# A change to a kernel

A Trainium2 kernel in Tile. Each change is traced through the code before it is run; then its result is given, and at the end why.

## The inputs

From the reference program:

~~~python
D_MODEL = 1024
BATCH = 1
SEQ = 512
DEPTH = 2
HEAD_DIM = 64
BLOCK = 128
A_HEADS = 8
A_KV_HEADS = 2
WINDOW = 128
B_HEADS = 8
FOX_BIAS_INIT = 3.0
C_HEADS = 8
IDX_HEADS = 4
IDX_DIM = 64
DSA_TOPK_MAX = 256
D_HEADS = 8
MLA_Q_RANK = 256
MLA_KV_RANK = 128
MLA_NOPE = 64
MLA_ROPE = 32
MLA_V = 64
ROPE_THETA = 10000.0
N_EXPERTS = 16
N_GROUPS = 4
EXPERTS_PER_GROUP = N_EXPERTS // N_GROUPS
TOPK_GROUPS = 1
TOPK_EXPERTS = 2
D_FF_EXPERT = 512
LN_EPS = 1e-5
RMS_EPS = 1e-6
ALPHA = (2 * DEPTH) ** 0.25
BETA = (8 * DEPTH) ** -0.25
N_EVEN = (DEPTH + 1) // 2
N_ODD = DEPTH // 2
MIX_WIDTH = A_HEADS * HEAD_DIM + B_HEADS * HEAD_DIM
EVEN_SIZES = (A_HEADS * HEAD_DIM, A_KV_HEADS * HEAD_DIM, A_KV_HEADS * HEAD_DIM,
              B_HEADS * HEAD_DIM, B_HEADS * HEAD_DIM, B_HEADS * HEAD_DIM, B_HEADS)
EVEN_VALUE_SLOTS = (2, 5)
ODD_VALUE_SLOTS = (2,)
kernel_name = 'hybrid_swa_fox_dsa_mla_grouped_moe_deepnorm'
_drawn_inputs = setup_inputs
def setup_inputs(seed: int = 0) -> dict:
    key = jax.random.key(seed)
    ks = jax.random.split(key, 20)
    nrm = lambda k, shape, scale: jax.random.normal(k, shape, jnp.float32) * scale
    even_in, odd_in = sum(EVEN_SIZES), sum(ODD_SIZES)
    ukv_scale = jnp.tile(jnp.concatenate([jnp.ones((MLA_NOPE,), jnp.float32),
                                          jnp.full((MLA_V,), BETA, jnp.float32)]), D_HEADS)
    return {
        'x': nrm(ks[0], (BATCH, SEQ, D_MODEL), 1.0),
        'even_w_in': nrm(ks[1], (N_EVEN, D_MODEL, even_in), D_MODEL ** -0.5) * _col_scale(EVEN_SIZES, EVEN_VALUE_SLOTS),
        'even_b_f': FOX_BIAS_INIT + nrm(ks[2], (N_EVEN, B_HEADS), 0.1),
        'even_sinks': nrm(ks[3], (N_EVEN, A_HEADS), 1.0),
        'odd_w_in': nrm(ks[4], (N_ODD, D_MODEL, odd_in), D_MODEL ** -0.5) * _col_scale(ODD_SIZES, ODD_VALUE_SLOTS),
        'odd_q_norm': 1.0 + nrm(ks[5], (N_ODD, MLA_Q_RANK), 0.02),
        'odd_kv_norm': 1.0 + nrm(ks[6], (N_ODD, MLA_KV_RANK), 0.02),
        'odd_w_uq': nrm(ks[7], (N_ODD, MLA_Q_RANK, D_HEADS * (MLA_NOPE + MLA_ROPE)), MLA_Q_RANK ** -0.5),
        'odd_w_ukv': nrm(ks[8], (N_ODD, MLA_KV_RANK, D_HEADS * (MLA_NOPE + MLA_V)), MLA_KV_RANK ** -0.5) * ukv_scale,
        'w_o': nrm(ks[9], (DEPTH, MIX_WIDTH, D_MODEL), MIX_WIDTH ** -0.5 * BETA),
        'ln_g': 1.0 + nrm(ks[10], (DEPTH, 2, D_MODEL), 0.02),
        'ln_b': nrm(ks[11], (DEPTH, 2, D_MODEL), 0.02),
        'router_w': nrm(ks[12], (D_MODEL, N_EXPERTS), D_MODEL ** -0.5),
        'router_b': nrm(ks[13], (N_EXPERTS,), 0.01),
        'moe_w_gate': nrm(ks[14], (DEPTH, N_EXPERTS, D_MODEL, D_FF_EXPERT), D_MODEL ** -0.5),
        'moe_w_up': nrm(ks[15], (DEPTH, N_EXPERTS, D_MODEL, D_FF_EXPERT), D_MODEL ** -0.5 * BETA),
        'moe_w_down': nrm(ks[16], (DEPTH, N_EXPERTS, D_FF_EXPERT, D_MODEL), D_FF_EXPERT ** -0.5 * BETA),
    }
def setup_inputs(seed=0):
    import zlib
    import numpy as np
    out = dict(_drawn_inputs(seed))
    spreads = {}
    factors = {'even_b_f': 56.952,
     'even_sinks': 5.367,
     'odd_q_norm': 8.0,
     'odd_kv_norm': 8.0,
     'odd_w_uq': 2.9}
    for name, (base, spread) in spreads.items():
        noise = np.random.default_rng([zlib.crc32(name.encode()), seed]).standard_normal(out[name].shape)
        drawn = base * np.exp(spread * noise) if base else spread * noise
        out[name] = jnp.asarray(drawn.astype(out[name].dtype))
    for name, factor in factors.items():
        out[name] = (out[name] * factor).astype(out[name].dtype)
    return out
~~~

## The kernel

This version passes the check below. Parts that the changes do not touch are left out, as marked.

~~~python
from contextlib import ExitStack, nullcontext
import numpy as np
import concourse.bass as bass
import concourse.tile as tile
from concourse import mybir
from concourse._compat import with_exitstack
F32 = mybir.dt.float32
F32R = mybir.dt.float32r
F16 = mybir.dt.float16
BF16 = mybir.dt.bfloat16
I32 = mybir.dt.int32
U32 = mybir.dt.uint32
# ... lines 13 to 17 left out
D = 1024
S = 512
NT = 4
KD = 8
HD = 64
NE = 16
FF = 512
ALPHA = 4.0 ** 0.25
LN_EPS = 1e-5
# ... lines 27 to 29 left out
CAP = 96
OOB = 2048.0
PS_A, PS_S, PS_T, PS_O = 2, 3, 2, 1
RING = 5
AHEAD = (2, 3, 4, 0, 1, 5, 6, 8, 9, 10, 12, 13, 7, 14, 11, 15)
LN1_DVE = (0, 0, 1024, 1024)
# ... lines 36 to 44 stand in the diff
    half = 16
    inv = np.float32(10000.0) ** (-np.arange(half, dtype=np.float32) / np.float32(half))
    ang = np.arange(S, dtype=np.float32)[:, None] * inv[None, :].astype(np.float32)
    return np.ascontiguousarray(
        np.concatenate([np.cos(ang), np.sin(ang)], axis=1).astype(np.float32))
@with_exitstack
def trunk_kernel(ctx: ExitStack, tc, x_in, even_w_in, even_b_f, even_sinks, odd_w_in,
                 odd_q_norm, odd_kv_norm, odd_w_uq, odd_w_ukv, w_o, ln_g, ln_b, router_w,
                 router_b, moe_w_gate, moe_w_up, moe_w_down, rope_cs, out):
    nc = tc.nc
    V, A, G, T = nc.vector, nc.scalar, nc.gpsimd, nc.tensor
    const = ctx.enter_context(tc.tile_pool(name="const", bufs=1))
    dram = ctx.enter_context(tc.tile_pool(name="dram", bufs=1, space=DRAM))
    ps = ctx.enter_context(tc.tile_pool(name="ps", bufs=1, space=PSUM))
    hl = ctx.enter_context(tc.tile_pool(name="hl", bufs=4))
    wp = ctx.enter_context(tc.tile_pool(name="wp", bufs=3))
    sm = ctx.enter_context(tc.tile_pool(name="sm", bufs=2))
    xo = ctx.enter_context(tc.tile_pool(name="xo", bufs=1))
    class Rows:
        def __init__(self, tag, dt=F32R):
            self.t = [xo.tile([128, 4, S], dt, name=f"{tag}{j}", tag=f"{tag}{j}") for j in range(2)]
# ... lines 66 to 69 left out
    def ps_s():
        return ps.tile([128, 512], F32, name="ps_s", tag="s", bufs=PS_S)
    def ps_o():
        return ps.tile([128, 512], F32, name="ps_o", tag="o", bufs=PS_O)
# ... lines 74 to 79 left out
    V.tensor_scalar(ident, jp, 0.0, None, op0=ALU.is_equal)
    tri = const.tile([128, 128], F32, name="tri")
    V.tensor_scalar(tri, jp, 0.0, None, op0=ALU.is_ge)
    tri16 = const.tile([128, 128], F16, name="tri16")
    V.tensor_scalar(tri16, jp, 0.0, None, op0=ALU.is_gt)
# ... lines 85 to 93 left out
    V.tensor_scalar(trib, jp, 0.0, NEG, op0=ALU.is_gt, op1=ALU.mult)
    idb = const.tile([128, 128], BF16, name="idb")
    V.tensor_scalar(idb, jp, 0.0, None, op0=ALU.is_equal)
# ... lines 97 to 99 left out
    V.tensor_tensor(out=wbias, in0=wbias, in1=ndist[:, 256:512], op=ALU.add)
# ... lines 101 to 118 left out
    def spread(dst, src):
        nc.gpsimd.dma_start(dst[0:1, :], src.unsqueeze(0))
        G.partition_broadcast(dst, dst[0:1, :], channels=128)
# ... lines 122 to 124 left out
    in_order = [False]
    def first(ins):
        return tc.keep_in_program_order(ins) if in_order[0] else ins
    def wload(pieces, a, b, push=False):
        t = wp.tile([128, 2048], F32, name="wraw", tag="w")
        v = t[:, :a * b].rearrange("p (a b) -> p a b", a=a)
        for dst, src in pieces(v):
            with tc.issue_after(hold[0].ins) if hold[0] else nullcontext():
                last = nc.sync.dma_start(dst, src)
        if push:
            hold[0] = last
        return v
# ... lines 137 to 146 left out
    def ksplit(w, n, eng=V):
        rows = []
        for u in range(w.shape[1] // n):
            h, l = unit(w[:, u * n:(u + 1) * n, :], eng[u] if isinstance(eng, list) else eng)
            rows += [(h[:, j, :], l[:, j, :]) for j in range(n)]
        return rows
    def mm3(o, lh, ll, rh, rl, first, last):
        T.matmul(o, lh, rh, start=first, stop=False)
        T.matmul(o, lh, rl, start=False, stop=False)
        T.matmul(o, ll, rh, start=False, stop=last)
    def split_to(hdst, ldst, src):
        first(A.copy(hdst, src))
        first(V.tensor_tensor(out=ldst, in0=src, in1=hdst.bitcast(F32), op=ALU.subtract))
    def rsqrt(var, eps, n, pin=lambda ins: ins):
        def new(nm, dt=F32, bufs=2):
            return sm.tile([128, NT], dt, name=nm, bufs=bufs)[:, 0:n]
        def square(r, v):
            c = new("rs_c")
            if n == 1:
                pin(V.scalar_tensor_tensor(out=c, in0=r, scalar=v, in1=r, op0=ALU.mult, op1=ALU.mult))
            else:
                pin(V.tensor_tensor(out=c, in0=r, in1=r, op=ALU.mult))
                pin(V.tensor_tensor(out=c, in0=c, in1=v, op=ALU.mult))
            return c
        v, h, q, p, r, o = new("rs_v"), new("rs_h"), new("rs_q", I32), new("rs_p"), new("rs_r"), new("rs_o", F32, 8)
        pin(V.tensor_scalar(v, var, eps, None, op0=ALU.add))
        pin(V.tensor_scalar(q, v.bitcast(I32), -0.5, float(0x5F3759DF), op0=ALU.mult, op1=ALU.add))
        pin(V.tensor_scalar(h, v, -0.5 * 0.375 ** 3, None, op0=ALU.mult))
        q = q.bitcast(F32)
        c = square(q, v)
        pin(V.scalar_tensor_tensor(out=p, in0=c, scalar=-10.0 / 3, in1=c, op0=ALU.add, op1=ALU.mult))
        pin(V.scalar_tensor_tensor(out=r, in0=p, scalar=5.0, in1=q, op0=ALU.add, op1=ALU.mult))
        c = square(r, h)
        pin(V.scalar_tensor_tensor(out=o, in0=c, scalar=1.5 * 0.375, in1=r, op0=ALU.add, op1=ALU.mult))
        return o
    def ln_stats(sts):
        n = len(sts)
        mv = sm.tile([128, n, 2], F32, name="mv", tag=f"mv{n}")
        for j, st in enumerate(sts):
            V.bn_aggr(mv[:, j, :], st)
        return mv, rsqrt(mv[:, :, 1], LN_EPS, n)
    def ln_apply(y, mu, rs, gb, bb):
        V.scalar_tensor_tensor(out=y, in0=y, scalar=mu, in1=gb, op0=ALU.subtract, op1=ALU.mult)
        V.scalar_tensor_tensor(out=y, in0=y, scalar=rs, in1=bb, op0=ALU.mult, op1=ALU.add)
    def minus(mu, rs):
        nm = sm.tile([128, 1], F32, name="nmr", bufs=4)
        V.scalar_tensor_tensor(out=nm, in0=mu, scalar=-1.0, in1=rs, op0=ALU.mult, op1=ALU.mult)
        return nm
    def affine(x, gb, bb, nv):
        for e, cs in ((G, slice(0, D - nv)), (V, slice(D - nv, D))):
            if cs.start < cs.stop:
                e.tensor_tensor(out=x[:, cs], in0=x[:, cs], in1=gb[:, cs], op=ALU.mult)
                e.tensor_tensor(out=x[:, cs], in0=x[:, cs], in1=bb[:, cs], op=ALU.add)
    xr = [None] * NT
    def new_xr(j, nm="xr"):
        return xo.tile([128, 2, D], F32, name=f"{nm}{2 * j}", tag=f"xr{2 * j}")
# ... lines 203 to 220 left out
    def proj_n(rows, XH, XL, i, n, midway=None):
# ... lines 222 to 253 left out
    def softmax(work, Sp, n, bias=None, slopes=None, sink=None, norm=V):
        pt, _ = pair(n, lambda: work.tile([128, 512], F32, name="p", tag="p"))
        mx = sm.tile([128, 2], F32, name="mx", bufs=4)
        sums = sm.tile([128, 2], F32, name="sums", bufs=4)
        for h in range(2):
            if bias:
                V.tensor_tensor_reduce(out=pt[h], in0=Sp[h], in1=bias[h], scale=1.0,
                                       scalar=(sink[0][:, h:h + 1] if sink else TAKEN), op0=ALU.add, op1=ALU.max,
                                       accum_out=mx[:, h:h + 1])
            else:
                V.tensor_reduce(out=mx[:, h:h + 1], in_=Sp[h], axis=AX.X, op=ALU.max)
        nm = sm.tile([128, 2], F32, name="nm", bufs=4)
# ... lines 266 to 272 left out
        for h in range(2):
            A.activation(out=pt[h], in_=(pt if bias else Sp)[h], func=AF.Exp,
                         bias=nm[:, h:h + 1], scale=(slopes[0][h] if slopes else 1.0), accum_out=sums[:, h:h + 1])
# ... lines 276 to 283 left out
    def pv(work, pt, nb, O, c0, vcols):
# ... lines 285 to 289 left out
        pT, pTa = pair(n, lambda: work.tile([128, 512], F32, name="pT", tag="pT", bufs=3))
# ... lines 291 to 298 left out
    aff = const.tile([128, NT, NE], F32, name="aff")
# ... lines 300 to 304 left out
    def router_fold(l):
        gbT = const.tile([128, 2, KD], F32, name="gbT", tag="gbT")
        for j, src in enumerate((ln_g[l, 0], ln_b[l, 0])):
            nc.gpsimd.dma_start(gbT[:, j, :].unsqueeze(2), src.rearrange("(k p a) -> p k a", p=128, a=1))
        rwgb = const.tile([128, 2, KD, NE], F32, name="rwgb", tag="rwgb")
        for j in range(2):
            V.tensor_tensor(out=rwgb[:, j], in0=rw, in1=gbT[:, j, :].unsqueeze(2).to_broadcast([128, KD, NE]), op=ALU.mult)
        p = ps_t()
        T.matmul(p[:, 0:2 * KD * NE], ones, rwgb.rearrange("p j k e -> p (j k e)"), start=True, stop=True)
        sc = const.tile([128, 2, NE], F32, name="rsc", tag="rsc")
        V.tensor_reduce(out=sc, in_=p[:, 0:2 * KD * NE].rearrange("p (j k e) -> p j e k", j=2, k=KD), axis=AX.X, op=ALU.add)
        rwg = rwgb[:, 0]
        V.scalar_tensor_tensor(out=rwg, in0=sc[:, 0:1, :].to_broadcast([128, KD, NE]), scalar=-1.0 / D, in1=rwg,
                               op0=ALU.mult, op1=ALU.add)
        return rwg, sc[:, 1, :]
    def choose(t0, t1):
        n = t1 - t0
        ts_ = slice(t0, t1)
        sel = sm.tile([128, NT, NE], F32, name="sel", bufs=1)[:, 0:n]
        V.tensor_tensor(out=sel, in0=aff[:, ts_], in1=rb.unsqueeze(1).to_broadcast([128, n, NE]), op=ALU.add)
        sg = sel.rearrange("p t (g j) -> p (t g) j", j=4)
        pr = sm.tile([128, 16, 6], F32, name="pr", bufs=1)[:, 0:4 * n]
        V.tensor_tensor(out=pr[:, :, 0:2], in0=sg[:, :, 0:2], in1=sg[:, :, 2:4], op=ALU.add)
        V.tensor_tensor(out=pr[:, :, 2:4], in0=sg[:, :, 0:4:2], in1=sg[:, :, 1:4:2], op=ALU.add)
        V.tensor_tensor(out=pr[:, :, 4:5], in0=sg[:, :, 0:1], in1=sg[:, :, 3:4], op=ALU.add)
        V.tensor_tensor(out=pr[:, :, 5:6], in0=sg[:, :, 1:2], in1=sg[:, :, 2:3], op=ALU.add)
        gs = sm.tile([128, NT, 4], F32, name="gs")[:, 0:n]
        V.tensor_reduce(out=gs.rearrange("p t g -> p (t g)"), in_=pr, axis=AX.X, op=ALU.max)
        gm = sm.tile([128, NT], F32, name="gm")[:, 0:n]
        V.tensor_reduce(out=gm, in_=pr.rearrange("p (t g) c -> p t (g c)", t=n), axis=AX.X, op=ALU.max)
        gm2 = sm.tile([128, NT], F32, name="gm2")[:, 0:n]
        if n == 1:
            V.scalar_tensor_tensor(out=gs, in0=gs, scalar=gm, in1=desc4.unsqueeze(1), op0=ALU.is_equal, op1=ALU.mult)
            V.tensor_reduce(out=gm2, in_=gs, axis=AX.X, op=ALU.max)
            V.scalar_tensor_tensor(out=sg, in0=gs.rearrange("p t g -> p (t g)").unsqueeze(2).to_broadcast([128, 4, 4]),
                                   scalar=gm2, in1=sg, op0=ALU.subtract, op1=ALU.add)
        else:
            V.tensor_tensor(out=gs, in0=gs, in1=gm.unsqueeze(2).to_broadcast([128, n, 4]), op=ALU.is_equal)
            V.tensor_tensor(out=gs, in0=gs, in1=desc4.unsqueeze(1).to_broadcast([128, n, 4]), op=ALU.mult)
            V.tensor_reduce(out=gm2, in_=gs, axis=AX.X, op=ALU.max)
            V.tensor_tensor(out=gs, in0=gs, in1=gm2.unsqueeze(2).to_broadcast([128, n, 4]), op=ALU.subtract)
            V.tensor_tensor(out=sg, in0=gs.rearrange("p t g -> p (t g)").unsqueeze(2).to_broadcast([128, 4 * n, 4]),
                            in1=sg, op=ALU.add)
        m8 = sm.tile([128, NT, 8], F32, name="rm8", bufs=1)
        i8 = sm.tile([128, NT, 8], U32, name="ri8", bufs=1)
        for i in range(n):
            V.max(m8[:, i, :], sel[:, i, :])
        for i in range(n):
            V.max_index(i8[:, i, :], m8[:, i, :], sel[:, i, :])
        f8 = sm.tile([128, NT, 2], F32, name="rf8")[:, 0:n]
        V.tensor_copy(f8, i8[:, 0:n, 0:2])
        V.tensor_tensor(out=O[:, ts_].rearrange("p t c e -> p (t c) e"), in0=io16.unsqueeze(1).to_broadcast([128, 2 * n, NE]),
                        in1=f8.rearrange("p t c -> p (t c)").unsqueeze(2).to_broadcast([128, 2 * n, NE]), op=ALU.is_equal)
        V.tensor_tensor(out=M[:, ts_], in0=O[:, ts_, 0, :], in1=O[:, ts_, 1, :], op=ALU.add)
    def weights():
        t = sm.tile([128, NT, 2, NE], F32, name="gt", tag="gt", bufs=1)
        V.tensor_tensor(out=t, in0=O, in1=aff.unsqueeze(2).to_broadcast([128, NT, 2, NE]), op=ALU.mult)
        a2 = sm.tile([128, NT, 2], F32, name="a2")
        V.tensor_reduce(out=a2, in_=t, axis=AX.X, op=ALU.add)
        as_ = sm.tile([128, NT], F32, name="as_")
        V.tensor_tensor(out=as_, in0=a2[:, :, 0], in1=a2[:, :, 1], op=ALU.add)
        V.reciprocal(as_, as_)
        V.tensor_tensor(out=gates, in0=a2, in1=as_.unsqueeze(2).to_broadcast([128, NT, 2]), op=ALU.mult)
    def slots(sl, oh0, t0, t1):
        pp = ps_s()
        n = t1 - t0
        T.matmul(pp[:, 0:n * NE], tri16, M[:, t0:t1].rearrange("p t e -> p (t e)"), start=True, stop=(t1 == 1))
        for j in range(1, t1):
            a = max(t0, j)
            T.matmul(pp[:, (a - t0) * NE:n * NE], ones16, M[:, a - j:t1 - j].rearrange("p t e -> p (t e)"),
                     start=False, stop=(j == t1 - 1))
        V.scalar_tensor_tensor(out=sl[:, t0:t1], in0=pp[:, 0:n * NE].rearrange("p (t e) -> p t e", e=NE), scalar=1.0,
                               in1=M[:, t0:t1], op0=ALU.add, op1=ALU.mult)
        return V.tensor_tensor(out=oh0[:, t0:t1], in0=slot1.unsqueeze(1).to_broadcast([128, n, CAP]),
                               in1=sl[:, t0:t1, 0:1].to_broadcast([128, n, CAP]), op=ALU.is_equal)
    def first_rows(ps2, oh0, t0, t1):
        for c in range(2):
            if t0 == 0:
                T.matmul(ps2[c][:, 0:4 * CAP], idb, cm[:, 0:2 * CAP].bitcast(BF16), start=True, stop=False)
            for k in range(4):
                for i in range(t0, t1):
                    T.matmul(ps2[c][:, k * CAP:(k + 1) * CAP], xr[i][:, (c * 4 + k) * 128:(c * 4 + k + 1) * 128],
                             oh0[:, i, :], start=False, stop=(i == NT - 1 and k == 3))
    def after_slots(sl):
        Of = O.rearrange("p t c e -> p (t c) e")
        t = sm.tile([128, NT, 2, NE], F32, name="pt", tag="gt", bufs=1)
        V.tensor_tensor(out=t, in0=O, in1=sl.unsqueeze(2).to_broadcast([128, NT, 2, NE]), op=ALU.mult)
        pos = sm.tile([128, NT * 2], F32, name="pos")
        V.tensor_reduce(out=pos, in_=t.rearrange("p t c e -> p (t c) e"), axis=AX.X, op=ALU.add)
        R = sm.tile([128, NT * 2, 2, NE], F32, name="R", bufs=1)
        V.tensor_tensor(out=R[:, :, 0, :], in0=Of, in1=recc.rearrange("p t c -> p (t c)").unsqueeze(2).to_broadcast([128, 8, NE]),
                        op=ALU.mult)
        weights()
        V.tensor_tensor(out=R[:, :, 1, :], in0=Of, in1=gates.rearrange("p t c -> p (t c)").unsqueeze(2).to_broadcast([128, 8, NE]),
                        op=ALU.mult)
        sp = ps_s()
        for j in range(NT * 2):
            eq = sm.tile([128, CAP], F32, name="eq")
            V.tensor_scalar(eq, slot1, pos[:, j:j + 1], None, op0=ALU.is_equal)
            T.matmul(sp[:CAP, 0:2 * NE], eq, R[:, j].rearrange("p c e -> p (c e)"), start=(j == 0), stop=(j == NT * 2 - 1))
        V.tensor_scalar(idx[:CAP], sp[:CAP, 0:NE], OOB, None, op0=ALU.add)
        A.activation(out=gslot[:CAP], in_=sp[:CAP, NE:2 * NE], func=AF.Copy, scale=1.0 / ALPHA)
    def for_the_end(sl, oht, flag):
        p = ps_t()
        for i in range(NT):
            eq = sm.tile([128, CAP], F32, name="eq")
            V.tensor_scalar(eq, slot1, sl[:, i, NE - 1:NE], None, op0=ALU.is_equal)
            T.transpose(p[:CAP, i * 128:(i + 1) * 128], eq, ident)
        A.copy(oht, p[:CAP, :])
        cnt = ps_t()
        for j in range(NT):
            T.matmul(cnt[:, 0:NE], ones16, M[:, j, :], start=(j == 0), stop=(j == NT - 1))
        V.tensor_reduce(out=flag, in_=cnt[:, 0:NE], axis=AX.X, op=ALU.max)
    def half_proj(chunk, oH, oL, g, i):
        o = ps_a()
        for k in range(4):
            ts_ = slice(i * 128, (i + 1) * 128)
            mm3(o, oH[4 * g + k][:, ts_], oL[4 * g + k][:, ts_], *chunk[k], k == 0, k == 3)
        return o
    def out_proj0(chunk_src, oH, oL, g, cs=range(2)):
        for c in cs:
            rows = ksplit(wload(chunk_src(c, g), 4, 512), 2, G)
            for i in range(NT):
# ... lines 428 to 497 stand in the diff
        with tc.tile_pool(name="ev", bufs=1) as ev, tc.tile_pool(name="evw", bufs=4) as work:
            XH = Rows("XH")
            XL = Rows("XL")
            sink = ev.tile([128, 8], F32, name="sink")
# ... lines 502 to 512 left out
            def q_tiles(j):
                return ev.tile([128, 4, S], F32R, name="qs", tag=f"qs{j}")
            def k_pair(j):
                return ev.tile([128, 2, 2, S], F32R, name="ks", tag=f"ks{j}")
            kb0 = [k_pair(1), k_pair(2)]
            qa0 = q_tiles(0)
            oA = ev.tile([128, 4, S], F32, name="oA")
            oB = ev.tile([128, 2, S], F32, name="oB")
            def cols(c0, n):
                return lambda v: [(v, w[:, :, c0:c0 + n])]
            def q_a(g, qs):
                W = wload(lambda v: [(v[:, :, 0:128], w[:, :, g * 128:g * 128 + 128]),
# ... lines 525 to 545 left out
            def values(n, trans=False):
                rows = []
# ... lines 548 to 602 left out
            def attn_b(bs, qs, ks, dst, by_tile=False):
# ... lines 604 to 626 left out
                else:
                    for b in bs:
                        O = ps_o()
# ... lines 630 to 635 left out
            stack_k(proj_t(wload(cols(512, 128), 8, 128), XH, XL), [ka[:, a] for a in range(2)])
            q0 = q_a(0, qa0)
            attn_a(0, q0)
            q1 = q_a(1, q_tiles(1))
            attn_a(1, q0)
            values(1)
            attn_a(2, q1)
            forget()
            attn_a(3, q1)
            ks, q0 = k_b(0, kb0), q_b(0, q_tiles(0))
            for b in range(2):
                attn_b([b], q0, ks, lambda O: A.copy(oB[:, b, :], O))
            ks, q1 = k_b(1, [k_pair(0), k_pair(1)]), q_b(1, q_tiles(1))
            oH = Rows("XH")
            oL = Rows("XL")
            def wo_src(c, g):
                cs = slice(c * 512, c * 512 + 512)
                if g == 0:
                    return lambda v: [(v[0:64], wo[0:256, cs].rearrange("(k p) c -> p k c", p=64)),
                                      (v[64:128], wo[256:512, cs].rearrange("(k p) c -> p k c", p=64))]
                return lambda v: [(v, wo[512:1024, cs].rearrange("(k p) c -> p k c", p=128))]
            for b in range(4):
                split_to(oH[b], oL[b], oA[:, b, :])
            for b in range(4, 6):
                split_to(oH[b], oL[b], oB[:, b - 4, :])
            def split_tile(i, O):
# ... lines 662 to 677 stand in the diff
            XH = Rows("XH")
            XL = Rows("XL")
            for i in range(NT):
                transpose_x(i, XH, XL)
            cst = od.tile([128, NT, 32], F32, name="cst")
            vc = od.tile([128, NT, 64], F32, name="vc")
            wi = od.tile([128, NT, 4], F32, name="wi")
            kc = od.tile([128, 2, S], F32R, name="kc")
            score = {i: od.tile([128, (i + 1) * 128], F32, name=f"sc{i}") for i in range(1, NT)}
            dk = od.tile([96, 8, S], F32, name="dk")
            dq = od.tile([96, 8, S], F32, name="dq")
            vd = od.tile([128, 4, S], F32, name="vd")
# ... lines 690 to 694 left out
            def rope(dst, x, i, nh, scl, tg):
# ... lines 696 to 698 left out
                t = [work.tile([128, nh, 16], F32, name=f"rp{tg}{j}", tag=f"rp{tg}{j}", bufs=1) for j in range(4)]
# ... lines 700 to 703 left out
            rows = []
            for kh in range(2):
                rows += ksplit(ahead.pop(0) if ahead else latent_load(kh), 2, G)
            latq = [hl.tile([128, 1024], F32R, name="latq", tag=t).rearrange("p (k t) -> p k t", k=2) for t in ("H", "L")]
            latk = [hl.tile([128, 1024], F32R, name="latk", tag=t)[:, 0:512] for t in ("H", "L")]
            for i in range(NT):
                o = proj_n(rows, XH, XL, i, 484)
                A.copy(vc[:, i, :], o[:, 0:64])
                A.activation(out=wi[:, i, :], in_=o[:, 64:68], func=AF.Copy, scale=0.5)
                sq = work.tile([128, S], F32, name="sq", tag="pT", bufs=3)
# ... lines 714 to 759 left out
            rows = ksplit(wload(lambda v: [(v, odd_w_uq[0].rearrange("(k p) c -> p k c", p=128))], 2, 768), 1, G)
            def up_q(i):
                ts_ = slice(i * 128, (i + 1) * 128)
                for c in range(2):
                    cs = slice(c * 384, (c + 1) * 384)
# ... lines 765 to 803 left out
            def q_c(g):
                W = wload(lambda v: [(v, w[:, :, g * 256:(g + 1) * 256])], 8, 256)
# ... lines 806 to 810 left out
            def attn_d(b, dst):
                O = ps_o()
                for i in range(NT):
# ... lines 814 to 816 left out
                    Sp = [ps_s()[:, 0:n] for _ in range(2)]
                    for h in range(2):
                        T.matmul(Sp[h], dq[:, 2 * b + h, qs], dk[:, 2 * b + h, :n], start=True, stop=False)
                        causal(Sp[h], nb)
                    pt = softmax(work, Sp, n, norm=G)
                    pv(work, pt, nb, O, i * 128, lambda j, h: vd[:, j, (2 * b + h) * 64:(2 * b + h) * 64 + 64])
                dst(O)
            def attn_c(i):
                O = ps_o()
                nb = i + 1
                n = nb * 128
                for b in range(4):
                    Sp = [ps_s()[:, 0:n] for _ in range(2)]
                    for h in range(2):
                        logits(Sp[h], qc[b // 2][:, 2 * (b % 2) + h, i * 128:(i + 1) * 128], kc[:, :, :n])
                    pt = softmax(work, Sp, n, [score[i] if i else wbias[:, 128:256]] * 2,
                                 ([2.0 ** -(2 * b + 1), 2.0 ** -(2 * b + 2)], nslope[:, 2 * b:2 * b + 2]))
                    pv(work, pt, nb, O, b * 128, lambda j, h: vc[:, j, :])
                ts_ = slice(i * 128, (i + 1) * 128)
                split_to(oH.t[0][:, :, ts_], oL.t[0][:, :, ts_], O.rearrange("p (b t) -> p b t", b=4))
# ... lines 837 to 842 stand in the diff
                if f == "d" and oH is None:
                    attn_d(n, lambda O: A.copy(oR[:, n, :], O))
                elif f == "d":
                    attn_d(n, lambda O: split_to(oH[4 + n], oL[4 + n], O))
                elif f == "q":
                    q_c(n)
                elif f == "R":
                    oH, oL = Rows("XH"), Rows("XL")
                elif f == "r":
                    split_to(oH[4 + n], oL[4 + n], oR[:, n, :])
                elif f == "t":
                    top_keys(n)
                    key_bias(n)
                elif f == "c":
# ... lines 857 to 863 stand in the diff
        prev = [None]
        ahead = {}
        eH, eL, lH, lL = ("XH0", "XL0", "XH1", "XL1") if l == 0 else ("XH1", "XL1", "XH0", "XL0")
        w_ = "w" * RING + "v"
        slot_of = "eE" + "ssswwl" + w_[2:] + "ppxp" + "01" + ("sss" + w_ + "ppp" + "01") * 3 + w_ * 16
        xg_of = {}
        def spare(nm):
            return mo.tile([128, 2048], F32, name=nm, tag="sp", bufs=3)
        def load(w, e, c):
            if (w, e, c) in ahead:
                return ahead.pop((w, e, c))
            k = nload[0]
            nload[0] += 1
            return fetch(slot_of[k], w, e, c)
        def fetch(t, w, e, c, chain=False):
            if t == "s":
                t = spare("wraw4")
            elif t == "v":
                t = mo.tile([128, 2048], F32, name="wraw4", tag="v")
# ... lines 883 to 889 stand in the diff
                t = mo.tile([128, 2048], F32, name="wraw2", tag="w2", bufs=RING)
            v = t.rearrange("p (a b) -> p a b", a=4)
            if w == "d":
                src = moe_w_down[l, e].rearrange("(k p) d -> p k d", p=128)[:, :, c * 512:(c + 1) * 512]
            else:
                src = (moe_w_gate if w == "g" else moe_w_up)[l, e].rearrange("(k p) f -> p k f", p=128)[:, c * 4:c * 4 + 4, :]
            with tc.issue_after(prev[0].ins) if chain and prev[0] else nullcontext():
                prev[0] = hold[0] = nc.sync.dma_start(v, src)
            return v
        def gather(e):
            if len(xgs) == 2 and nload[0] > len(AHEAD):
                m4 = xo.tile([128, 2, D], F32, name="m4", tag=lH)
                xgs.extend(m4[:CAP, j, :] for j in range(2))
            xg_of[e] = xgs.pop(0)
            G.indirect_dma_start(out=xg_of[e], out_offset=None, in_=x1d[:, :],
                                 in_offset=bass.IndirectOffsetOnAxis(ap=idx[:CAP, e:e + 1], axis=0),
                                 bounds_check=S - 1, oob_is_err=False)
        def rows_in(e):
            xg = xg_of.pop(e)
            xgs.append(xg)
            for c in range(2):
                p = ps_t()
                for k in range(4):
                    T.transpose(p[:, k * CAP:(k + 1) * CAP], xg[:, (c * 4 + k) * 128:(c * 4 + k + 1) * 128],
                                ident[:CAP, :CAP])
                put_rows(c, p)
        def put_rows(c, p):
            split_to(gH[:, c * 4:c * 4 + 4, :].rearrange("p k t -> p (k t)"),
                     gL[:, c * 4:c * 4 + 4, :].rearrange("p k t -> p (k t)"), p[:, 0:4 * CAP])
        def up(w, e, first=None, n=1):
            os_ = [ps_s()[:CAP, 0:FF // n] for _ in range(n)]
            for c in range(2):
                rows = first[c] if first else ksplit(load(w, e, c), 2, low_of(w, e, c))
                for j, o in enumerate(os_):
                    cs = slice(j * FF // n, (j + 1) * FF // n)
                    for k in range(4):
# ... lines 926 to 937 stand in the diff
            hL = mo.tile([128, 4, CAP], F32R, name="hL", tag="hL")
            for j in range(n):
                p = ps_t()
                ks = slice(j * 4 // n, (j + 1) * 4 // n)
                for k in range(ks.start, ks.stop):
                    T.transpose(p[:, k * CAP:(k + 1) * CAP], sg[:, k * 128:(k + 1) * 128], ident[:CAP, :CAP])
                split_to(hH[:, ks].rearrange("p k t -> p (k t)"), hL[:, ks].rearrange("p k t -> p (k t)"),
                         p[:, ks.start * CAP:ks.stop * CAP])
            return hH, hL
        def down_load(e):
            return [load("d", e, c) for c in range(2)]
        def low_of(w, e, c):
            return [G if 2 * c + u in LOW_ON_POOL.get((w, e), ()) else V for u in range(2)]
        def down(e, raw, hH, hL):
            for c in range(2):
                cs = slice(c * 512, (c + 1) * 512)
                rows = ksplit(raw[c], 2, low_of("d", e, c))
                o = ps_a()
                for k in range(4):
                    mm3(o[:CAP], hH[:, k, :], hL[:, k, :], rows[k][0], rows[k][1], k == 0, k == 3)
                yield c, cs, o
# ... lines 959 to 965 stand in the diff
            G.indirect_dma_start(out=yd[:, :], out_offset=bass.IndirectOffsetOnAxis(ap=idx[:CAP, e:e + 1], axis=0),
                                 in_=yos[e % 2], in_offset=None, bounds_check=S - 1, oob_is_err=False, compute_op=ALU.add)
        queue = list(range(3, NE))
        sg = h = None
        order = [(w, e, c) for e in range(4) for w in "gud" for c in range(2)]
        order.sort(key=lambda x: (3 * (x[1] + (x[0] == "d")) + "gud".index(x[0])))
        for k in AHEAD:
# ... lines 973 to 988 stand in the diff
        for e in range(NE):
            g = up("g", e, None if e else g0)
            if sg:
                h = hidden(sg)
# ... lines 993 to 999 stand in the diff
            if e < last:
                rows_in(e + 1)
                while xgs and len(queue):
                    gather(queue.pop(0))
                if h:
                    scatter(e - 1, *h)
        raw = down_load(last)
        lnt = spare("lnt").rearrange("p (c d) -> p c d", c=2)
        gb, bb = lnt[:, 0, :], lnt[:, 1, :]
        spread(gb, ln_g[l, 1])
        spread(bb, ln_b[l, 1])
        following()
        for i in range(NT):
            if i % 2 == 0:
                new_x(i // 2)
            with tc.issue_after(hold[0].ins):
                hold[0] = nc.sync.dma_start(xr[i], yd[i * 128:(i + 1) * 128, :])
        gl = gslot[:CAP, last:last + 1]
        sq = spare("sq")[:, 0:D]
        ls = sm.tile([128, NT, 8], F32, name="ls", bufs=1)
        rs_of = {}
        def keep(ins):
            return tc.keep_in_program_order(ins)
        def part(i, c):
            cs = slice(c * 512, (c + 1) * 512)
            q = ps_s()
            for j in range(2):
                T.matmul(q, oht[:, i * 128:(i + 1) * 128], m2[:CAP, j, cs], start=(j == 0), stop=(j == 1))
            keep(V.tensor_tensor_reduce(out=xr[i][:, cs], in0=q, in1=xr[i][:, cs], scale=1.0,
                                        scalar=(ls[:, i, 0:1] if c else 0.0), op0=ALU.add, op1=ALU.add,
                                        accum_out=ls[:, i, c:c + 1]))
        def centre(i):
            keep(V.tensor_scalar(ls[:, i, 2:3], ls[:, i, 1:2], -1.0 / (D * 32), None, op0=ALU.mult))
            keep(V.tensor_scalar(ls[:, i, 3:4], ls[:, i, 1:2], -1.0 / D, None, op0=ALU.mult))
            A.activation(out=sq, in_=xr[i], func=AF.Square, bias=ls[:, i, 2:3], scale=1.0 / 32, accum_out=ls[:, i, 4:5])
        def scales(i, j):
            rs = rsqrt(ls[:, i:j, 4], LN_EPS / ALPHA ** 2, j - i, keep)
# ... lines 1037 to 1044 left out
        def end(i):
            cs, vs = slice(0, D - LN2_DVE), slice(D - LN2_DVE, D)
# ... lines 1047 to 1053 left out
        for steps, (c, cs, o) in zip(TAIL_ORDER[l].split("/"), down(last, raw, *h)):
# ... lines 1055 to 1059 left out
    def dense_moe(l, finish):
        with tc.tile_pool(name="de", bufs=1) as de:
            gd = dram.tile([NE, S], F32, name=f"gd{l}")
            xt = Rows("XH", F32)
            lgs = de.tile([128, NT, NE], F32, name="dlg")
            for i in range(NT):
# ... lines 1066 to 1071 left out
                lg = ps_t()
# ... lines 1073 to 1082 left out
            for i in range(NT):
                p = ps_t()
                T.transpose(p[0:NE, 0:128], g2[:, i, 0, :], ident)
                gt = de.tile([NE, 128], F32, name=f"dgt{i}")
                A.copy(gt, p[0:NE, 0:128])
                nc.sync.dma_start(gd[:, i * 128:(i + 1) * 128], gt)
            with tc.For_i(0, NE, 1) as e:
# ... lines 1090 to 1099 left out
                for m in range(4):
                    ms = slice(m * 128, (m + 1) * 128)
                    og, ou = ps_s(), ps_s()
                    for o, wt in ((og, wg), (ou, wu)):
                        for k in range(KD):
                            T.matmul(o, wt[:, k, ms], xt[k], start=(k == 0), stop=(k == KD - 1))
                    A.activation(out=hT[:, m, :], in_=og, func=AF.Silu)
                    V.tensor_tensor(out=hT[:, m, :], in0=hT[:, m, :], in1=ou, op=ALU.mult)
                for i in range(NT):
                    for c in range(2):
                        cs = slice(c * 512, (c + 1) * 512)
                        o = ps_a()
                        for m in range(4):
                            T.matmul(o, hT[:, m, i * 128:(i + 1) * 128], wd[:, m, cs], start=(m == 0), stop=(m == 3))
                        V.scalar_tensor_tensor(out=xr[i][:, cs], in0=o, scalar=ge[:, i:i + 1], in1=xr[i][:, cs],
                                               op0=ALU.mult, op1=ALU.add)
            gb = de.tile([128, D], F32, name="dlng")
            bb = de.tile([128, D], F32, name="dlnb")
            spread(gb, ln_g[l, 1])
            spread(bb, ln_b[l, 1])
            for i in range(NT):
                st = sm.tile([128, 2, 6], F32, name="st", tag="st", bufs=4)
                for c in range(2):
                    V.bn_stats(st[:, c, :], xr[i][:, c * 512:(c + 1) * 512])
                mv, rs = ln_stats([st])
                ln_apply(xr[i], mv[:, 0, 0:1], rs, gb, bb)
                finish(i)
    def write_out(i):
        nc.sync.dma_start(out[0, i * 128:(i + 1) * 128, :], xr[i])
    flags = const.tile([128, 2], F32, name="flags")
    def x_load(i):
        nc.sync.dma_start(xr[i], x_in[0, i * 128:(i + 1) * 128, :])
    x1d0 = dram.tile([S, D], F32, name="x1d0")
# ... lines 1133 to 1141 stand in the diff
    layer(1, odd_mixer(early), x1d1, yd1, lambda: None, write_out)
    most = const.tile([128, 1], I32, name="most")
    V.tensor_reduce(out=flags[:, 0:1], in_=flags, axis=AX.X, op=ALU.max)
    V.tensor_copy(most, flags[:, 0:1])
    full = nc.values_load(most[0:1, 0:1], min_val=0, max_val=S)
    hold[0] = None
    with tc.If(full > CAP):
# ... lines 1149 to 1155 stand in the diff
_OUTS = [((1, 512, 1024), 'float32')]
def kernel(**inputs):
    import concourse.bacc as _bacc
    from concourse.bass_utils import run_bass_kernel_spmd as _run
    nc = _bacc.Bacc("TRN2", target_bir_lowering=False, num_devices=1)
# ... lines 1161 to 1163 left out
    for name, a in given.items():
        arrays[f"in_{name}_dram"] = a
        args.append(nc.dram_tensor(f"in_{name}_dram", a.shape, mybir.dt.from_np(a.dtype), kind="ExternalInput").ap())
    for i, (shape, dtype) in enumerate(_OUTS):
        dt = mybir.dt.from_np(np.dtype(dtype))
        args.append(nc.dram_tensor(f"out_{i}_dram", shape, dt, kind="ExternalOutput").ap())
# ... lines 1170 to 1174 left out
~~~

## The check

Each version is built for the chip and then run in the instruction-level simulator with its race detector on. The run must end, and the outputs must be finite and agree with the reference within bounds. A version can fail by a data race, a semaphore race, a deadlock, NaN or inf, wrong values, a read of memory that it has not written, or a refusal by the build. The simulator fills memory that was never written with NaN and refuses most reads of bytes that still belong to an earlier tile. Tile gives a tile its slot at its first write; tiles of one tag take their slots in the order in which the code first writes them, while other ready work may be reordered; a deadlock over slots is found when the kernel is built.

## Change 1, to the kernel above

~~~diff
--- before.py
+++ after.py
@@ -36,9 +36,8 @@
 LN2_DVE = 768
 LN2_POOL = 256
 LOW_ON_POOL = {("d", 14): (3,), ("d", 15): (2,)}
-EVEN_ORDER = "a0 a1 a2 a3 o0 o1"
-ODD_ORDER = "d0 q0 d1 q1 R0 d2 d3 r0 r1 t1 t2 t3 c0 c1 o0 o1 c2 c3"
-ROUTE_ORDER = "y0 l0 y1 l1 y2 l2 c03 y3 l3 r03 c34 r34"
+EVEN_ORDER = "a0 o0 a1 o1 S0 y0 a2 y1 a3 y2 h3"
+ODD_ORDER = "d0 q0 d1 q1 R0 d2 d3 r0 r1 t1 t2 t3 c0 c1 o0 o1 S0 c2 y0 y1 c3 y2 h3"
 TAIL_ORDER = ("p00 p10 p20 p30 / p01 c0 p11 c1 m0 m1 n02 p21 c2 p31 c3 e0 e1 m2 m3 n24 e2 e3",
               "p00 p10 / p20 p30 p01 c0 p11 c1 p21 c2 p31 c3 m0 m1 n04 e0 m2 e1 m3 e2 e3")
 def rope_tables():
@@ -428,70 +427,72 @@
                 ys = xr[i][:, c * 512:(c + 1) * 512]
                 V.scalar_tensor_tensor(out=ys, in0=ys, scalar=ALPHA, in1=half_proj(rows, oH, oL, g, i),
                                        op0=ALU.mult, op1=ALU.add)
-    def out_proj(l, chunk_src, oH, oL, g, x1d, yd, work, main):
-        lnt = wp.tile([128, 2, D], F32, name="lnt", tag="w")
-        gb, bb = lnt[:, 0, :], lnt[:, 1, :]
-        spread(gb, ln_g[l, 0])
-        spread(bb, ln_b[l, 0])
-        sts = [sm.tile([128, 2, 6], F32, name="st", tag="st", bufs=4) for _ in range(NT)]
-        if main:
-            rwg, rsc = router_fold(l)
-            u = sm.tile([128, NT, NE], F32, name="u", bufs=1)
-            lgs = ps_s()[:, 0:2 * NT * NE].rearrange("p (c t e) -> p c t e", c=2, t=NT)
-            sl = sm.tile([128, NT, NE], F32, name="sl", bufs=1)
-            work.tile([128, 2048], F32, name="wraw4", tag="v")
-            work.tile([128, 4, CAP], F32R, name="hH", tag="hH")
-            work.tile([128, 4, CAP], F32R, name="hL", tag="hL")
-            work.tile([128, 152], F32, name="gap")
-            oht = work.tile([CAP, S], F32R, name="oht")
-            oh0 = work.tile([128, NT, CAP], F32, name="oh0")
-        rows = [ksplit(wload(chunk_src(c, g), 4, 512), 2) for c in range(2)]
-        def tile_y(i):
+    class OutProj:
+        def __init__(self, l, chunk_src, oH, oL, g, x1d, yd, main):
+            self.oH, self.oL, self.g, self.x1d, self.yd, self.main = oH, oL, g, x1d, yd, main
+            lnt = wp.tile([128, 2, D], F32, name="lnt", tag="w")
+            self.gb, self.bb = lnt[:, 0, :], lnt[:, 1, :]
+            spread(self.gb, ln_g[l, 0])
+            spread(self.bb, ln_b[l, 0])
+            self.ls = sm.tile([128, NT, 8], F32, name="ls1", tag="ls", bufs=1)
+            if main:
+                self.rwg, self.rsc = router_fold(l)
+                self.u = sm.tile([128, NT, NE], F32, name="u", bufs=1)
+                self.lg = sm.tile([128, NT, 2, NE], F32, name="lg", tag="gt", bufs=1)
+                self.sl = sm.tile([128, NT, NE], F32, name="sl", bufs=1)
+            self.rows = [ksplit(wload(chunk_src(c, g), 4, 512), 2) for c in range(2)]
+        def y(self, i, room):
             for c in range(2):
                 ys = xr[i][:, c * 512:(c + 1) * 512]
-                V.tensor_tensor(out=ys, in0=ys, in1=half_proj(rows[c], oH, oL, g, i), op=ALU.add)
-                V.bn_stats(sts[i][:, c, :], ys)
-                if main:
+                V.tensor_tensor_reduce(out=ys, in0=half_proj(self.rows[c], self.oH, self.oL, self.g, i), in1=ys, scale=1.0,
+                                       scalar=(self.ls[:, i, 0:1] if c else 0.0), op0=ALU.add, op1=ALU.add,
+                                       accum_out=self.ls[:, i, c:c + 1])
+                if self.main:
                     p = ps_t()
                     for k in range(4):
                         T.transpose(p[:, k * 128:(k + 1) * 128], ys[:, k * 128:(k + 1) * 128], ident)
-                    yT = work.tile([128, 512], F32, name="yT", tag="sg", bufs=2)
+                    yT = room()
                     A.copy(yT, p)
                     for k in range(4):
-                        T.matmul(lgs[:, c, i, :], yT[:, k * 128:(k + 1) * 128], rwg[:, c * 4 + k, :],
+                        T.matmul(p[:, 0:NE], yT[:, k * 128:(k + 1) * 128], self.rwg[:, c * 4 + k, :],
                                  start=(k == 0), stop=(k == 3))
-        def tile_ln(i):
-            mv, rs = ln_stats(sts[i:i + 1])
-            if main:
-                V.scalar_tensor_tensor(out=u[:, i, :], in0=lgs[:, 0, i, :], scalar=rs, in1=rsc, op0=ALU.mult, op1=ALU.add)
-                V.scalar_tensor_tensor(out=u[:, i, :], in0=lgs[:, 1, i, :], scalar=rs, in1=u[:, i, :], op0=ALU.mult, op1=ALU.add)
-                A.activation(out=aff[:, i, :], in_=u[:, i, :], func=AF.Sigmoid)
-            A.activation(out=xr[i], in_=xr[i], func=AF.Identity, scale=rs, bias=minus(mv[:, 0, 0:1], rs))
-            affine(xr[i], gb, bb, LN1_DVE[i])
-            nc.gpsimd.dma_start(x1d[i * 128:(i + 1) * 128, :], xr[i])
-            if main:
-                nc.gpsimd.dma_start(yd[i * 128:(i + 1) * 128, :], xr[i])
-        if not main:
-            for i in range(NT):
-                tile_y(i)
-                tile_ln(i)
-            return
-        ps2 = None
-        for f, *n in ROUTE_ORDER.split():
-            i = int(n[0])
-            if f == "y":
-                tile_y(i)
-            elif f == "l":
-                tile_ln(i)
-            elif f == "c":
-                choose(i, int(n[1]))
-            else:
-                j = int(n[1])
-                if i == 0:
-                    ps2 = [ps_o(), ps_s()]
-                oh = slots(sl, oh0, i, j)
-                first_rows(ps2, oh0, i, j)
-        return sl, ps2, oht, oh
+                    V.tensor_copy(self.lg[:, i, c, :], p[:, 0:NE])
+        def ln(self, i, room):
+            ls = self.ls[:, i]
+            V.tensor_scalar(ls[:, 2:3], ls[:, 1:2], -1.0 / (D * 32), None, op0=ALU.mult)
+            sq = room().bitcast(BF16)
+            A.activation(out=sq, in_=xr[i], func=AF.Square, bias=ls[:, 2:3], scale=1.0 / 32, accum_out=ls[:, 4:5])
+            rs = rsqrt(ls[:, 4:5], LN_EPS, 1)
+            if self.main:
+                u = self.u[:, i, :]
+                V.scalar_tensor_tensor(out=u, in0=self.lg[:, i, 0, :], scalar=rs, in1=self.rsc, op0=ALU.mult, op1=ALU.add)
+                V.scalar_tensor_tensor(out=u, in0=self.lg[:, i, 1, :], scalar=rs, in1=u, op0=ALU.mult, op1=ALU.add)
+                A.activation(out=aff[:, i, :], in_=u, func=AF.Sigmoid)
+            nm = sm.tile([128, 1], F32, name="nmr", bufs=4)
+            V.scalar_tensor_tensor(out=nm, in0=ls[:, 2:3], scalar=32.0, in1=rs, op0=ALU.mult, op1=ALU.mult)
+            A.activation(out=xr[i], in_=xr[i], func=AF.Identity, scale=rs, bias=nm)
+            affine(xr[i], self.gb, self.bb, LN1_DVE[i])
+            nc.gpsimd.dma_start(self.x1d[i * 128:(i + 1) * 128, :], xr[i])
+            if self.main:
+                nc.gpsimd.dma_start(self.yd[i * 128:(i + 1) * 128, :], xr[i])
+    def all_routed(out, work):
+        work.tile([128, 2048], F32, name="wraw4", tag="v")
+        work.tile([128, 4, CAP], F32R, name="hH", tag="hH")
+        work.tile([128, 4, CAP], F32R, name="hL", tag="hL")
+        work.tile([128, 152], F32, name="gap")
+        oht = work.tile([CAP, S], F32R, name="oht")
+        oh0 = work.tile([128, NT, CAP], F32, name="oh0")
+        room = lambda: work.tile([128, 512], F32, name="yT", tag="sg", bufs=2)
+        n = NT - 1
+        out.y(n, room)
+        out.ln(n, room)
+        ps2 = [ps_o(), ps_s()]
+        slots(out.sl, oh0, 0, n)
+        first_rows(ps2, oh0, 0, n)
+        choose(n, NT)
+        oh = slots(out.sl, oh0, n, NT)
+        first_rows(ps2, oh0, n, NT)
+        return out.sl, ps2, oht, oh
     def even_mixer():
         w = even_w_in[0].rearrange("(k p) c -> p k c", p=128)
         wo = w_o[0]
@@ -662,16 +663,25 @@
                 ts_ = slice(i * 128, (i + 1) * 128)
                 split_to(oH.t[1][:, 2:4, ts_], oL.t[1][:, 2:4, ts_], O)
             last = attn_b((2, 3), q1, ks, split_tile, True)
+            room = lambda: work.tile([128, 512], F32, name="yT", tag="pT", bufs=3)
             for f, n in EVEN_ORDER.split():
+                n = int(n)
                 if f == "a":
-                    last(int(n))
+                    last(n)
+                elif f == "o":
+                    out_proj0(wo_src, oH, oL, 0, (n,))
+                elif f == "S":
+                    out = OutProj(0, wo_src, oH, oL, 1, x1d0, yd0, True)
+                elif f == "y":
+                    out.y(n, room)
+                    out.ln(n, room)
                 else:
-                    out_proj0(wo_src, oH, oL, 0, (int(n),))
-            return wo_src, oH, oL, 1
+                    choose(0, n)
+            return out
     def latent_load(kh, push=False):
         w = odd_w_in[0, kh * 512:(kh + 1) * 512].rearrange("(k p) c -> p k c", p=128)
         return wload(lambda v: [(v[:, :, 0:64], w[:, :, 576:640]), (v[:, :, 64:484], w[:, :, 960:1380])], 4, 484, push)
-    def odd_mixer(ahead=()):
+    def odd_mixer(ahead=(), main=True):
         w = odd_w_in[0].rearrange("(k p) c -> p k c", p=128)
         wo = w_o[1]
         with tc.tile_pool(name="od", bufs=1, reuse_waits="tile") as od, tc.tile_pool(name="odw", bufs=4, reuse_waits="tile") as work:
@@ -837,6 +847,7 @@
             oR = od.tile([128, 2, S], F32, name="oR", tag="ki")
             def wo_src(c, g):
                 return lambda v: [(v, wo[g * 512:(g + 1) * 512, c * 512:(c + 1) * 512].rearrange("(k p) c -> p k c", p=128))]
+            room = lambda: work.tile([128, 512], F32, name="yT", tag="pT", bufs=3)
             oH = None
             for f, n in ODD_ORDER.split():
                 n = int(n)
@@ -857,7 +868,17 @@
                     attn_c(n)
                 elif f == "o":
                     out_proj0(wo_src, oH, oL, 1, (n,))
-            return wo_src, oH, oL, 0
+                elif f == "S":
+                    out = OutProj(1, wo_src, oH, oL, 0, x1d1, yd1, main)
+                elif f == "y":
+                    out.y(n, room)
+                    out.ln(n, room)
+                elif main:
+                    choose(0, n)
+            if not main:
+                out.y(NT - 1, room)
+                out.ln(NT - 1, room)
+            return out
     def moe(l, mo, sl, ps2, oht, oh, x1d, yd, flag, following, finish):
         last = NE - 1
         nload = [0]
@@ -883,7 +904,7 @@
             elif t == "p":
                 t = wp.tile([128, 2048], F32, name="wraw", tag="w")
             elif t in "eElx":
-                t = xo.tile([128, 2048], F32, name="wraw3", tag=dict(e=eH, E=eL, l=lL, x=lH)[t])
+                t = xo.tile([128, 2048], F32, name="wraw3", tag=dict(e=eH, E=eL, l=eL, x=lH)[t])
             elif t in "01":
                 t = new_xr(int(t), "wraw5").rearrange("p a b -> p (a b)")
             else:
@@ -926,12 +947,13 @@
                         mm3(o, gH[:, c * 4 + k, :], gL[:, c * 4 + k, :], rows[k][0][:, cs], rows[k][1][:, cs],
                             c == 0 and k == 0, c == 1 and k == 3)
             return os_
+        act_op = [None]
         def act(g, u, n=1):
             sg = mo.tile([128, FF], F32, name="sg", tag="sg", bufs=2)[:CAP]
             A.activation(out=sg, in_=g[0], func=AF.Silu)
             for j in range(n):
                 cs = slice(j * FF // n, (j + 1) * FF // n)
-                V.tensor_tensor(out=sg[:, cs], in0=sg[:, cs], in1=u[j], op=ALU.mult)
+                act_op[0] = V.tensor_tensor(out=sg[:, cs], in0=sg[:, cs], in1=u[j], op=ALU.mult)
             return sg
         def hidden(sg, n=1):
             hH = mo.tile([128, 4, CAP], F32R, name="hH", tag="hH")
@@ -959,7 +981,7 @@
         def scatter(e, hH, hL):
             raw = down_load(e)
             if not yos:
-                m3 = xo.tile([128, 2, D], F32, name="m3", tag=lL)
+                m3 = xo.tile([128, 2, D], F32, name="m3", tag=eL)
                 yos.extend(m3[:CAP, j, :] for j in range(2))
             for c, cs, o in down(e, raw, hH, hL):
                 A.activation(out=yos[e % 2][:, cs], in_=o[:CAP], func=AF.Copy, scale=gslot[:CAP, e:e + 1])
@@ -973,16 +995,16 @@
             ahead[order[k]] = fetch(slot_of[k], *order[k], True)
         nload[0] = len(AHEAD)
         m1 = xo.tile([128, 2, D], F32, name="m1", tag=eH)
-        m2 = xo.tile([128, 2, D], F32R, name="m2", tag=eL)
+        m2 = xo.tile([128, 2, D], F32R, name="m2", tag=lL)
         xgs, yos = [m1[:CAP, j, :] for j in range(2)], []
         gH, gL = (m2[:, j, 0:KD * CAP].rearrange("p (k t) -> p k t", k=KD) for j in range(2))
-        g0 = []
-        for c in range(2):
-            w = load("g", 0, c)
-            with tc.issue_after(oh.ins):
-                rows = ksplit(w[:, 0:2, :], 2)
+        with tc.issue_after(oh.ins):
+            in_order[0] = True
+            g0 = [ksplit(load("g", 0, 0), 2)]
+            for c in range(2):
                 put_rows(c, ps2[c])
-                g0.append(rows + ksplit(w[:, 2:4, :], 2))
+            g0.append(ksplit(load("g", 0, 1), 2))
+            in_order[0] = False
         after_slots(sl)
         for e in (1, 2):
             gather(e)
@@ -993,7 +1015,8 @@
             if e == last:
                 scatter(e - 1, *h)
             if e == 4:
-                for_the_end(sl, oht, flag)
+                with tc.issue_after(act_op[0].ins):
+                    for_the_end(sl, oht, flag)
             n = 2 if e == last else 1
             u = up("u", e, None, n)
             sg = act(g, u, n)
@@ -1133,9 +1156,9 @@
     x1d1 = dram.tile([S, D], F32, name="x1d1")
     yd0 = dram.tile([S, D], F32, name="yd0")
     yd1 = dram.tile([S, D], F32, name="yd1")
-    def layer(l, proj, x1d, yd, following, finish):
+    def layer(l, out, x1d, yd, following, finish):
         with tc.tile_pool(name="mo", bufs=1, reuse_waits="tile") as mo:
-            sl, ps2, oht, oh = out_proj(l, *proj, x1d, yd, mo, True)
+            sl, ps2, oht, oh = all_routed(out, mo)
             moe(l, mo, sl, ps2, oht, oh, x1d, yd, flags[:, l:l + 1], following, finish)
     early = []
     layer(0, even_mixer(), x1d0, yd0, lambda: early.extend(latent_load(kh, True) for kh in range(2)), lambda i: None)
@@ -1149,7 +1172,7 @@
         for i in range(NT):
             nc.sync.dma_start(xr[i], x1d0[i * 128:(i + 1) * 128, :])
         dense_moe(0, lambda i: None)
-        out_proj(1, *odd_mixer(), x1d1, None, None, False)
+        odd_mixer((), False)
         dense_moe(1, write_out)
 _INS = ['x', 'even_w_in', 'even_b_f', 'even_sinks', 'odd_w_in', 'odd_q_norm', 'odd_kv_norm', 'odd_w_uq',
         'odd_w_ukv', 'w_o', 'ln_g', 'ln_b', 'router_w', 'router_b', 'moe_w_gate', 'moe_w_up', 'moe_w_down']
~~~

### Trace

1. Hunks in order.
   - Order strings: `EVEN_ORDER` and `ODD_ORDER` gain S, y and h steps; `ROUTE_ORDER` goes.
   - `out_proj` becomes class `OutProj` (wp "w", sm "ls", "u", "gt", "sl", hl H/L, PSUM a and t) plus `all_routed` (mo tags, PSUM o and s).
   - Both mixers gain `room` (tag "pT", bufs 3) and return `out`; `odd_mixer` gains `main`.
   - `fetch` code "l" and `m3` move from lL to eL; `m2` moves from eL to lL.
   - `act_op` records the product in `act`; `for_the_end` is issued after it.
   - `g0` is built under `issue_after(oh.ins)` with `in_order` set, and both `put_rows` now stand between the two splits.
   - `layer` takes `out`; the fallback calls `odd_mixer((), False)`.

2. Do the order strings parse, and does each y come after its data? Even: a0 o0 a1 o1 S0 y0 a2 y1 a3 y2 h3. Both `out_proj0` calls cover all four row tiles of both halves, so ALPHA times x plus the first half is complete before S0. Group g=1 reads `oH[4..7]`; blocks 4 and 5 are split before the loop, and 6 and 7 per tile by `split_tile(i)`. y0 follows a0, y1 a1, y2 a2, and y3 in `all_routed` follows a3. "h3" reaches `choose(0, 3)` through the else branch. Odd: c0 c1 o0 o1 S0 c2 y0 y1 c3 y2 h3; g=0 reads `oH[0..3]`, written per tile by `attn_c`. y2 follows c2 and y3 follows c3.

3. Names. `out = OutProj(...)` is local to each mixer, so `write_out` still sees the kernel's output. `x1d0`, `yd0`, `x1d1` and `yd1` are closure variables assigned before the mixer calls. With `main` false, `y` and `ln` skip `lg`, `rwg` and `u`, and `choose` is skipped; tile 3 is handled after the loop. Nothing reads an attribute that was not made.

4. Statistics. For c=0 the seed is 0.0 and the sum goes to column 0; for c=1 the seed is column 0 and column 1 holds the total. Column 2 is -sum/32768, that is -mean/32. Square of (x/32 - mean/32), summed, is the sum of (x-mean)²/1024, the variance. `rsqrt(ls[:, 4:5], LN_EPS, 1)` takes the n=1 branch with [128,1] scalars. `nm` = (-mean/32)·32·rs = -mean·rs. This agrees with the old normalization. `tensor_tensor_reduce` has one PSUM input and one SBUF input, which is legal for VectorE.

5. `sq = room().bitcast(BF16)`: 512 fp32 are 1024 bf16, the width of `xr[i]`. Does the bf16 output degrade the variance? The Trainium skill on ScalarE activation tables says the accumulator adds the fp32 results, and `accum_out` is an F32 column. `sq` itself is never read. Closed for values; no builder rule against it is printed.

6. Router logits. `p = ps_t()` takes four transposes, `A.copy(yT, p)` reads all 512 columns, then four matmuls write `p[:, 0:NE]` with start on k=0. The copy must finish before the matmul both by WAR and because the matmul reads yT. Start clears the bank's bits and overwrites; k=1..3 add, with no other group open in that bank. `tensor_copy` then writes `lg[:, i, c, :]`. Both halves are written before `ln(i)` reads them, and u = lg0·rs + rsc + lg1·rs as before. The copy out and all transposes are ordered by tile tracking.

7. sm tags. `lg` shares "gt" with `after_slots` and `weights`; its last read is `ln(3)`, in code before `after_slots`. `ls1` shares "ls" with the `ls` of `moe`, written only in the tail. Both have equal shapes, [128,4,2,16] and [128,4,8]. Space does not grow.

8. Slots across a longer life. wp "w" has 3: `lnt` and two raw chunks, the chunks free after `ksplit`. No later mixer step after S0 in the printed order calls `wload`. hl H and L have 4 each: two chunks of two units fill them until y3. `attn_c` and the even tile attention print no hl use, though the by-tile body is left out. The first further taker is the g0 split, after y3's matmuls. "pT" with 3 slots serves pv, yT and sq in code order; at most two of these tiles are needed together, so no holder waits for one that has no slot.

9. PSUM. s has 3: in `all_routed`, `ps2[1]` holds one and each `pp` another. o has 1: `ps_o()` comes after the last attention O is split. `first_rows` opens with t0=0, then adds tile 3; no start lies between. The order slots(0,3), choose(3,4), slots(3,4) equals the old route. M for tiles 0 to 2 is written by `choose(0,3)` in the mixer.

10. Tags eL and lL. Layer 0: eL is XL0, free after o0 and o1; lL is XL1, free after y3. Layer 1 swaps them, matching its g=0 last half. `order[1]` = (g,0,1) in code E and `order[7]` = (u,1,1) in code l now share eL. AHEAD fetches 2,3,4,0,1,5,6,8,9,10,12,13,7,14,11,15. Fetch 7 waits until tile 1 has been split, although that split stands later in the code. Is there a cycle? The split of g0 chunk 1 needs DMA 1 (earlier in the chain), hl slots (freed by y3), `oh`, and the `put_rows` kept before it.

11. `put_rows` needs `ps2` and `m2`. `m2` sits in lL, whose latest earlier tenant is oL, finished at y3. Had `m2` stayed in eL behind fetch 7, `put_rows` would come before the split that frees it; the moved tag avoids this. Fetches 14, 11 and 15 wait behind 7 in the chain, but they carry d1, g2 and d1, none needed by g0. No cycle; only delay. Fetch 15 wants a "w" slot, freed after `affine` of tile 3.

12. `m3` in eL: first written in `scatter(0)` at e=1, after `up("u", 1)` consumed fetch 7. `m1` in eH follows fetch 0. Each tag's first writes follow code order.

13. `in_order`: the kept instructions are the `split_to` copies and subtractions, perhaps those in `unit`, whose lines are left out. Program order is c0 split, put_rows 0 and 1, c1 split; every producer precedes its consumer, and step 10 found no reverse edge. `issue_after(oh.ins)` touches VectorE only, and `oh` does not depend on those splits.

14. `act_op` at e=4 is the product of e=3, earlier on VectorE. `for_the_end` needs `sl`, `M` and two ps_t tiles; nothing in `act(3)` needs it. `oht` is written here and read in `part`.

15. Weighing: arithmetic, data order and tag order all close. The riskiest access is fetch 7 into eL while tile 1 waits for its split; it closes by `g0.append(ksplit(load("g", 0, 1), 2))` needing nothing from that fetch, with `m2` in lL. Residual doubt is the bf16 square output and the helper's pinning. The forecast is a pass.

Verdict before the run: it passes the check (chance of passing: 80 in 100).

### Result

The version passed the check.

## Why change 1 passed

A near version deadlocked:

~~~text
DeadlockException: Deadlock detected!
Tile m2_2763 (needed by I-2772, InstTensorCopy from kernel.py::157) is waiting for a slot of tag 'XL0' of pool 'xo' (bufs=1); all of that tag's slots are held by wraw3_2738.
Tile wraw4_3290 (needed by I-3291, InstDMACopy from kernel.py::918) is waiting for a slot of tag 'sp' of pool 'mo' (bufs=3); all of that tag's slots are held by wraw4_2730, wraw4_2732, wraw4_2734.
Tile wraw2_3356 (needed by I-3357, InstDMACopy from kernel.py::918) is waiting for a slot of tag 'w2' of pool 'mo' (bufs=5); all of that tag's slots are held by wraw2_2740, wraw2_2742, wraw2_2744, wraw2_2746, wraw2_2748.
[cut]
~~~

From that version to this one:

~~~diff
--- before.py
+++ after.py
@@ -905,5 +905,5 @@
                 t = wp.tile([128, 2048], F32, name="wraw", tag="w")
             elif t in "eElx":
-                t = xo.tile([128, 2048], F32, name="wraw3", tag=dict(e=eH, E=eL, l=lL, x=lH)[t])
+                t = xo.tile([128, 2048], F32, name="wraw3", tag=dict(e=eH, E=eL, l=eL, x=lH)[t])
             elif t in "01":
                 t = new_xr(int(t), "wraw5").rearrange("p a b -> p (a b)")
@@ -982,5 +982,5 @@
             raw = down_load(e)
             if not yos:
-                m3 = xo.tile([128, 2, D], F32, name="m3", tag=lL)
+                m3 = xo.tile([128, 2, D], F32, name="m3", tag=eL)
                 yos.extend(m3[:CAP, j, :] for j in range(2))
             for c, cs, o in down(e, raw, hH, hL):
@@ -996,5 +996,5 @@
         nload[0] = len(AHEAD)
         m1 = xo.tile([128, 2, D], F32, name="m1", tag=eH)
-        m2 = xo.tile([128, 2, D], F32R, name="m2", tag=eL)
+        m2 = xo.tile([128, 2, D], F32R, name="m2", tag=lL)
         xgs, yos = [m1[:CAP, j, :] for j in range(2)], []
         gH, gL = (m2[:, j, 0:KD * CAP].rearrange("p (k t) -> p k t", k=KD) for j in range(2))
~~~

The easiest place to break is the first write of `m2`. Inside `in_order[0] = True`, `put_rows(c, ps2[c])` runs before `g0.append(ksplit(load("g", 0, 1), 2))`. Its `split_to` copies through `first(A.copy(hdst, src))`, which is pinned to program order.

In the near version `m2` has `tag=eL`, XL0 in layer 0. That single slot already holds the fetch of code "E", `order[1]`, the second chunk of expert 0's gate. Only the later split frees it. So the copy waits for a slot whose release stands behind it. The message shows the wait: m2_2763, needed by an InstTensorCopy, waits for 'XL0', held by wraw3_2738; that the release stands behind the copy is read from the code. That this tile is `order[1]` is likely, from the tag. The waits on 'sp' (3 holders) and 'w2' (5 holders) are likely knock-on: those rings hold fetches 2, 3, 4 and 5, 6, 8, 9, 10.

Here `m2` has `tag=lL`, XL1, whose earlier tenant is the low half read last by `y(3)`, before `put_rows`. Code "l" moves to `eL`: fetch 7, `(u,1,1)`, waits for the second gate split, which does not need it. `m3` follows in `eL`, first written in `scatter(0)` after `up("u", 1)`. The deciding rule, that one tag's slot passes on only after its holder's release, comes from the message and the code's `bufs=1`.

The trace in hindsight. The forecast was right. Steps 10 and 11 decided it: the second gate split needs nothing from fetch 7, and `m2` in `lL` keeps `put_rows` clear of a slot freed only by a later split. Step 11 looked at `m2` behind fetch 7; the near version shows the holder can be the gate tile itself, the same backward edge.



Step 13 rested on the left-out `unit` when it said "perhaps"; that the gate splits are pinned is likely, and the deadlock fits it. Step 8 rested on the left-out by-tile attention body. The pass settles, for this check, both doubts of step 15: the bf16 output of the square in the simulator and the pinning at the build. It does not settle the bf16 output of the square for the chip.

To carry over. When a change pins instructions to program order or moves a tile to another single-slot tag, list that tag's tenants in first-write order and check that no holder's last access needs the next tenant's first write, by data, through a wait for another slot, by the order of a tag's first writes or by standing behind it in a pinned order.
